# A change to a kernel

A Trainium2 kernel in Tile. Each change is traced through the code before it is run; then its result is given, and at the end why.

## The inputs

From the reference program:

~~~python
D_MODEL = 1024
BATCH = 1
SEQ = 2048
DEPTH = 1
CHUNK = 64
N_LEFT_CHUNKS = 8
A_HEADS = 8
A_HEAD_DIM = 64
A_WIDTH = A_HEADS * A_HEAD_DIM
REL_CLIP = 128
R_HEADS = 8
R_KEY_DIM = 64
R_VAL_DIM = 128
R_QK_WIDTH = R_HEADS * R_KEY_DIM
R_V_WIDTH = R_HEADS * R_VAL_DIM
ROPE_BASE = 10000.0
NORM_EPS = 1e-6
GN_EPS = 1e-5
NEG_INF = -1e30
IN_SPLITS = (A_WIDTH, A_WIDTH, A_WIDTH, A_WIDTH, R_QK_WIDTH, R_QK_WIDTH, R_V_WIDTH, R_V_WIDTH, D_MODEL, D_MODEL)
IN_WIDTH = 4 * A_WIDTH + 2 * R_QK_WIDTH + 2 * R_V_WIDTH + 2 * D_MODEL
kernel_name = "hybrid_chunk_attn_retention_gated"
_drawn_inputs = setup_inputs
def setup_inputs(seed: int = 0) -> dict:
    key = jax.random.key(seed)
    ks = jax.random.split(key, 10)
    x = jax.random.normal(ks[0], (BATCH, SEQ, D_MODEL), jnp.float32)
    norm_gain = 1.0 + 0.01 * jax.random.normal(ks[1], (DEPTH, D_MODEL), jnp.float32)
    w_in = jax.random.normal(ks[2], (DEPTH, D_MODEL, IN_WIDTH), jnp.float32) * D_MODEL ** -0.5
    rel_bias = 0.5 * jax.random.normal(ks[3], (DEPTH, A_HEADS, 2 * REL_CLIP + 1), jnp.float32)
    gn_gain = 1.0 + 0.01 * jax.random.normal(ks[4], (DEPTH, R_V_WIDTH), jnp.float32)
    w_out_attn = jax.random.normal(ks[5], (DEPTH, A_WIDTH, D_MODEL), jnp.float32) * A_WIDTH ** -0.5
    w_out_ret = jax.random.normal(ks[6], (DEPTH, R_V_WIDTH, D_MODEL), jnp.float32) * R_V_WIDTH ** -0.5
    w_out = jax.random.normal(ks[7], (DEPTH, D_MODEL, D_MODEL), jnp.float32) * D_MODEL ** -0.5
    final_gain = 1.0 + 0.01 * jax.random.normal(ks[8], (D_MODEL,), jnp.float32)
    return {"x": x, "norm_gain": norm_gain, "w_in": w_in, "rel_bias": rel_bias,
            "gn_gain": gn_gain, "w_out_attn": w_out_attn, "w_out_ret": w_out_ret,
            "w_out": w_out, "final_gain": final_gain}
def setup_inputs(seed=0):
    import zlib
    import numpy as np
    out = dict(_drawn_inputs(seed))
    spreads = {}
    factors = {'norm_gain': 7.951, 'rel_bias': 5.108, 'gn_gain': 8.0, 'final_gain': 5.996}
    for name, (base, spread) in spreads.items():
        noise = np.random.default_rng([zlib.crc32(name.encode()), seed]).standard_normal(out[name].shape)
        drawn = base * np.exp(spread * noise) if base else spread * noise
        out[name] = __import__('jax').numpy.asarray(drawn.astype(out[name].dtype))
    for name, factor in factors.items():
        out[name] = (out[name] * factor).astype(out[name].dtype)
    return out
~~~

## The kernel

This version passes the check below. Parts that the changes do not touch are left out, as marked.

~~~python
from collections import deque
from contextlib import ExitStack
import numpy as np
import concourse.bass as bass
import concourse.tile as tile
from concourse import mybir
from concourse._compat import with_exitstack
from concourse.masks import make_identity
F32 = mybir.dt.float32
F32R = mybir.dt.float32r
BF16 = mybir.dt.bfloat16
I32 = mybir.dt.int32
# ... lines 13 to 17 left out
P = 128
# ... lines 19 to 24 left out
B = 512
NB = SEQ // B
T = 256
WIN = 640
ROPE_BASE = 10000.0
NORM_EPS = 1e-6
GN_EPS = 1e-5
MASK = 1e30
RSQRT_MAGIC = 1597463007.0
C_QA, C_KA, C_VA, C_GA = 0, 512, 1024, 1536
# ... lines 35 to 41 stand in the diff
PARTS = 8
RAWS = 3
SUMS = 3
LO_LAG = 4
CS = 6
E_PROJ = 23
E_ATT = 16
E_RET = 22
E_MRG = 23
# ... lines 51 to 80 left out
):
    nc = tc.nc
    gammas = [1.0 - 2.0 ** (-5.0 - h) for h in range(HEADS)]
    const = ctx.enter_context(tc.tile_pool(name="const", bufs=1))
    res = ctx.enter_context(tc.tile_pool(name="res", bufs=1))
    wp = ctx.enter_context(tc.tile_pool(name="wp", bufs=1))
    small = ctx.enter_context(tc.tile_pool(name="small", bufs=4))
# ... lines 88 to 91 left out
    def r32(ap):
        return ap.bitcast(F32)
    def ACC(name):
        return ps_acc.tile([P, 512], F32, tag="acc", name=name)
    def C(name, dt=F32):
        return wp.tile([P, 512], dt, tag="c", bufs=CS, name=name)
    def E(name, dt=F32, shape=(P, 512)):
        return epool[0].tile(list(shape), dt, tag="e", name=name)
    def TR(name):
        return xpool[0].tile([P, 512], F32, tag="tr", name=name)
    def D(name, shape, dt=F32):
        return dram.tile(list(shape), dt, name=name)
# ... lines 104 to 112 left out
    class Ordered:
# ... lines 114 to 129 left out
    ng = const.tile([P, 8], F32, name="ng")
# ... lines 131 to 133 left out
    R = [
# ... lines 135 to 173 left out
    def split(dst_h, dst_l, src, eng=None):
        act.copy(dst_h, src)
        (eng or dve).tensor_tensor(dst_l, src, r32(dst_h), ALU.subtract)
    PRODUCTS = [(0, "b11", "x"), (4, "t2", "y"), (5, "t3", "v"), (1, "b21", "x"),
                (3, "t1", "z"), (2, "t4", "w"), (6, "b22", "z")]
    def to_parts(m, k, t, eng=None):
        split(R[m][0][:, k, :], R[m][1][:, k, :], t, eng)
# ... lines 181 to 192 left out
    def emit(at=0):
# ... lines 194 to 197 left out
    def put(lag, dst, src):
        later(lag, lambda: dma(dst, src))
# ... lines 200 to 204 left out
    class Chunk:
        def __init__(self, job, c):
            self.job, self.c = job, c
            self.raw, self.parts, self.b = None, {}, None
            self.ps, self.started, self.done, self.got = {}, set(), set(), {}
        def load(self, js=None):
            self.raw = self.raw or []
            for j in range(self.job.kh) if js is None else js:
                raw = wp.tile([P, 4, T], F32, tag="raw", bufs=RAWS, name=f"raw_{self.job.name}_{self.c}_{j}")
                (dma if self.job.resident else act.dma_start)(raw, self.job.stream(self.c, j))
                self.raw.append(raw)
# ... lines 216 to 221 left out
        def make(self, key, src, eng):
            name = f"{self.job.name}_{self.c}_{key}"
            ws = [wp.tile([P, 4, P], F32R, tag="p", bufs=PARTS, name=f"w{i}_{name}") for i in "hl"]
            wh, wl = (self.shaped(w) for w in ws)
            act.copy(wh, src)
            soon(LO_LAG if strict[0] else 0, lambda: eng.tensor_tensor(wl, src, r32(wh), ALU.subtract))
            self.parts[key] = ws
        def matmuls(self, o, ws, rs, start, stop):
            for k in range(4):
                mm = lambda a, b, first, last: pe.matmul(
                    o, a[:, k, :], b[:, k, :], start=first, stop=last, skip_group_check=True
                )
                mm(ws[0], rs[0], start and k == 0, False)
                mm(ws[0], rs[1], False, False)
                mm(ws[1], rs[0], False, stop and k == 3)
                if k < 3:
                    yield True
        def bank(self, name):
            if name not in self.ps:
                two_pools = self.job.name == "out" and name in ("z", "w")
                self.ps[name] = (TR if two_pools else ACC)(f"ps_{self.job.name}_{self.c}_{name}")
            return self.ps[name]
    SUMS_OF = (("t1", "b12", "b11"), ("t2", "b22", "t1"), ("t3", "b12", "b22"), ("t4", "b21", "t2"))
    SUM_AT = {
        "p": {0: ("t1", "t2"), 4: ("t3",), 3: ("t4",)},
        "g": {0: ("t1", "t2"), 2: ("t3",), 6: ("t4",)},
        "f": {0: ("t1", "t2"), 2: ("t3",), 6: ("t4",)},
        "first": {0: ("t1",), 3: ("t2",), 2: ("t3",), 5: ("t4",)},
        "second": {1: ("t1", "t2"), 2: ("t3",), 5: ("t4",)},
# ... lines 251 to 256 stand in the diff
        def sum(self, dst, one, two, ring=None):
            b = self.b
            if dst in b:
                return
            name = f"{dst}_{self.job.name}_{self.c}"
            t = wp.tile([P, 4, P], F32, tag="t", bufs=SUMS, name=name) if ring is None else \
                ring(name).rearrange("p (k c) -> p k c", k=4)
            b[dst] = self.shaped(t)
            pool.tensor_tensor(b[dst], b[one], b[two], ALU.subtract)
        def before(self):
            def load(q):
                self.got[q] = self.job.before(self.c, *q)
            last = self.job.orders[self.c] == "l"
            for k, q in enumerate(((1, 1), (1, 0), (0, 1), (0, 0)) if last else ((0, 0), (1, 1), (1, 0), (0, 1))):
                later(1 + 3 * k, lambda q=q: load(q))
# ... lines 272 to 282 stand in the diff
            for s in SUMS_OF:
                if s[0] == PRODUCTS[n][1]:
                    self.sum(*s)
            late = pool if n in self.job.lo_pool else dve
            self.make(n, self.b[PRODUCTS[n][1]], late)
        def product(self, n):
            job = self.job
            m, _, bank = PRODUCTS[n]
            o = self.bank(bank)
            first = bank not in self.started
            self.started.add(bank)
            yield from self.matmuls(o, self.parts.pop(n), R[m], first, True)
            name = f"{job.name}_{self.c}"
            ps, done = self.ps, self.done
            done.add(n)
            if n == 0:
                self.u2 = C(f"u2_{name}")
                act.copy(self.u2, ps["x"])
            elif n == 1:
                dve.tensor_tensor(self.u2, ps["y"], self.u2, ALU.add)
            elif n == 2:
                self.u3 = C(f"u3_{name}")
                dve.tensor_tensor(self.u3, ps["v"], self.u2, ALU.add)
            elif n == 3:
                job.epilogue(self.c, 0, 0, ps["x"], True)
            elif n == 6:
                dve.tensor_tensor(self.u2, ps["z"], self.u2, ALU.add)
                job.epilogue(self.c, 0, 1, self.u2, False)
            if n in (2, 4) and {2, 4} <= done:
                c22 = C(f"c22_{name}")
                dve.tensor_tensor(c22, ps["z"], self.u3, ALU.add)
                job.epilogue(self.c, 1, 1, c22, False)
            if n in (2, 4, 5) and {2, 4, 5} <= done:
                dve.tensor_tensor(self.u3, ps["w"], self.u3, ALU.add)
                job.epilogue(self.c, 1, 0, self.u3, False)
    class Plain(Chunk):
# ... lines 319 to 321 left out
        def prepare(self, n):
            c, i, j = self.at(n)
            if i == 0:
                self.make((c, j), self.half(j, c), dve)
        def product(self, n):
            job = self.job
            c, i, j = self.at(n)
            ws = self.parts[c, j] if i == 0 else self.parts.pop((c, j))
            o = self.bank((c, i))
            yield from self.matmuls(o, ws, R[job.resident[i, j]], j == 0, j == job.kh - 1)
            if j == job.kh - 1:
                job.epilogue(self.c, i, c, o, self.got.pop((c, i)))
# ... lines 334 to 339 stand in the diff
            self.resident, self.lo_pool, self.before, self.front = resident, lo_pool, before, front
# ... lines 341 to 358 stand in the diff
            self.size = 4 * len(self.seq)
    ready = [0]
    seq = []
    def prime(n):
        while ready[0] < min(n, len(seq)):
            _, ch, k = seq[ready[0]]
            ch.prepare(k)
            ready[0] += 1
            if ahead[0] and strict[0] and ready[0] + 1 < len(seq):
                _, ch, k = seq[ready[0] + 1]
                if isinstance(ch, Strassen):
                    ch.sums(k)
    def dense(jobs):
        chunks = [ch for job in jobs for ch in job.chunks]
        following = dict(zip(chunks, chunks[1:]))
        starts = [k for k, (job, ch, n) in enumerate(seq) if isinstance(ch, Plain) and ch.at(n)[2] == 0]
        count, begins = {}, {}
        for at, (job, ch, n) in enumerate(seq):
            if isinstance(ch, Strassen):
                begins.setdefault(ch, at)
        sooner = {at - lead: (ch, [j]) for ch, at in begins.items() for j, lead in enumerate(RAW_LEADS)}
        one, two_, three = jobs[2].chunks[:3]
        for ch in (one, two_, three):
            for lead in RAW_LEADS:
                sooner.pop(begins[ch] - lead)
        two_.raw, three.raw = [], []
        at = begins[one]
        sooner[at - 9], sooner[at - 6] = (one, [0]), (one, [1])
        first_out = jobs[-1].chunks[0]
        at = begins[first_out]
# ... lines 389 to 391 left out
        operands = {begins[ch] - 2: ch for ch in begins if ch.job.before}
        for at, (job, ch, n) in enumerate(seq):
            free[0] = job.name[0] == "g"
            count[ch] = count.get(ch, 0) + 1
            if at in sooner:
                ch2, js = sooner[at]
                if ch2.raw is None or js[0]:
                    len(ch2.raw or ()) == js[0] and ch2.load(js)
            if count[ch] == job.when + 1 and ch in following and following[ch].raw is None:
                following[ch].load()
            prime(at + ahead[0] + 1)
            while starts and starts[0] <= at + job.lead:
                _, ch2, n2 = seq[starts.pop(0)]
# ... lines 405 to 407 left out
            for _ in ch.product(n):
                yield True
                free[0] = job.name[0] == "g"
            for fn in hooks.get((job.name, ch.c, n), ()):
                fn()
            yield True
    def step():
# ... lines 415 to 417 left out
        going = next(stream[0], None) is not None
# ... lines 419 to 427 left out
    def run_to(n):
        while steps[0] < n and step():
            pass
    def deviation(ss, rs, y, tmp, v):
        dve.scalar_tensor_tensor(v, ss[:, :, 0], DM * NORM_EPS, ss[:, :, 1], ALU.add, ALU.add)
        dve.tensor_scalar(tmp.bitcast(I32), v.bitcast(I32), 1, None, ALU.logical_shift_right)
        dve.tensor_scalar(y.bitcast(I32), tmp.bitcast(I32), -1.0, RSQRT_MAGIC, ALU.mult, ALU.add)
        for n in range(3):
            dve.scalar_tensor_tensor(tmp, y, -0.5, v, ALU.mult, ALU.mult)
            dve.tensor_tensor(tmp, tmp, y, ALU.mult)
            dve.scalar_tensor_tensor(rs if n == 2 else y, tmp, 1.5, y, ALU.add, ALU.mult)
    def start_up():
        nc.scalar.dma_start(ng, norm_gain.rearrange("o (k p) -> p (o k)", p=P))
        act.mul(ng, ng, DM ** 0.5)
        ch = jobs[0].chunks[:2]
        xa, xb = ([[E(f"x{i}_{t}_{f}") for f in range(2)] for t in range(4)] for i in "ab")
        junks = [C(f"junk_{k}") for k in range(2)]
        raws = [wp.tile([P, 4, T], F32, tag="raw", bufs=RAWS, name=f"raw_f{n}") for n in range(3)]
        for c in jobs[0].chunks[:3]:
            c.raw = []
        left, right = slice(0, P), slice(P, T)
        ch[0].b = {"b11": raws[0][:, :, left], "b12": raws[0][:, :, right],
                   "b21": raws[1][:, :, left], "b22": raws[1][:, :, right]}
        ch[1].b = {"b11": raws[2][:, :, left], "b12": raws[2][:, :, right]}
        def rows(xs, tok, t):
            for f in range(2):
                dma(xs[t][f], x[0, tok + t * P:tok + (t + 1) * P, 512 * f:512 * f + 512])
        def quarter(c, key):
            j, h = int(key[1]) - 1, int(key[2]) - 1
            dma(ch[c].b[key], w_cols(w_in, jobs[0].cols[c], 2, j)[:, :, h * P:(h + 1) * P])
        ss = {i: small.tile([P, 4, 2], F32, tag="ss", bufs=2, name=f"ss_{i}") for i in "ab"}
        nn = {i: [small.tile([P, 4], F32, tag=f"n{v}", bufs=2, name=f"n{v}_{i}") for v in range(4)] for i in "ab"}
        def squares(xs, i, t, on_dve=False):
            for f in range(2):
                junk = junks[on_dve].bitcast(BF16)[:, 512 * f:512 * f + 512]
                if on_dve:
                    dve.tensor_tensor_reduce(
                        junk, xs[t][f], xs[t][f], 1.0, 0.0, ALU.mult, ALU.add, ss[i][:, t, f:f + 1]
                    )
                else:
                    act.activation(junk, xs[t][f], AF.Square, accum_out=ss[i][:, t, f:f + 1])
        def chain(i, t0, t1):
            deviation(ss[i][:, t0:t1], *(n[:, t0:t1] for n in nn[i]))
        def scale(xs, i, t, f, on_act=False):
            r = nn[i][0][:, t:t + 1]
            if on_act:
                act.mul(xs[t][f], xs[t][f], r)
            else:
                dve.tensor_scalar(xs[t][f], xs[t][f], r, None, ALU.mult)
        def turn(ps, k, xs, f, ts=range(4)):
            for t in ts:
                pe.transpose(ps[:, t * P:(t + 1) * P], xs[t][f][:, k * P:(k + 1) * P], ident)
        def hi(m, k, ps, g):
            act.activation(R[m][0][:, k, :], ps, AF.Copy, scale=ng[:, g:g + 1])
        def lo(m, k, ps, g):
# ... lines 483 to 496 stand in the diff
                squares(xa, "a", t)
            if t0:
                prime(1)
            chain("a", t0, t0 + 2)
            for t in (t0, t0 + 1):
                scale(xa, "a", t, 0, t == 3)
            for k in range(4):
                turn(ps[k], k, xa, 0, (t0, t0 + 1))
            if not t0:
                for t in (0, 1):
                    scale(xa, "a", t, 1)
        squares(xb, "b", 0)
        squares(xb, "b", 1, True)
        for k in range(4):
            hi(0, k, ps[k], k)
            lo(0, k, ps[k], k)
# ... lines 513 to 610 stand in the diff
        def norm(t):
            xs = [E(f"xn_{t}_{f}") for f in range(2)]
            for f in range(2):
                dma(xs[f], x[0, 2 * B + t * P:2 * B + (t + 1) * P, 512 * f:512 * f + 512])
            def squares(f):
                act.activation(xs[f], xs[f], AF.Square, accum_out=ss[:, t, f:f + 1])
            for f in range(2):
                later(10 + 3 * f, lambda f=f: squares(f))
        def chain():
            tiny = TR("tiny")
            y = tiny[:, 0:8]
            tmp, v = (small.tile([P, 8], F32, tag=f"{n}8", bufs=1, name=f"{n}8") for n in "tv")
            deviation(ss, rs, y, tmp, v)
        for t in range(8):
            later(at + 14 * t, lambda t=t: norm(t))
        later(at + 14 * 8 + 12, chain)
        def piece(k):
            tiles = {}
            def fetch(i, f):
                a = tiles[i, f] = E(f"xs_{k}_{i}_{f}", shape=(P, 4, P))
                rows = x[0, (2 + i) * B:(3 + i) * B, 512 * f + k * P:512 * f + (k + 1) * P]
                dma(a, rows.rearrange("(t p) c -> p t c", p=P))
                later(8, lambda: scale(i, f))
            def scale(i, f):
# ... lines 635 to 637 left out
                later(6, lambda: turn(i, f))
            def turn(i, f):
                a = tiles[i, f]
                ps = TR(f"pst_{k}_{i}_{f}")
                for t in range(4):
                    pe.transpose(ps[:, t * P:(t + 1) * P], a[:, t, :], ident)
                a = tiles[i, f] = a.rearrange("p t c -> p (t c)")
                later(1, lambda: act.activation(a, ps, AF.Copy, scale=ng[:, 4 * f + k:4 * f + k + 1]))
            def store(m, t, lag):
                put(lag + 4, cscr[m][k], t)
            def first():
                s1 = tiles["s1"] = E(f"s1_{k}")
                pool.tensor_tensor(s1, tiles[1, 0], tiles[1, 1], ALU.add)
                store(2, tiles[1, 1], 2)
                store(3, s1, 4)
            def second():
                a11 = tiles[0, 0]
                s2 = tiles["s2"] = E(f"s2_{k}")
                dve.tensor_tensor(s2, tiles["s1"], a11, ALU.subtract)
                dve.tensor_tensor(tiles[1, 0], tiles[1, 0], a11, ALU.subtract)
                store(0, a11, 2)
                store(4, s2, 4)
                store(5, tiles[1, 0], 4)
            def third():
                a12 = tiles[0, 1]
                s4 = E(f"s4_{k}")
                pool.tensor_tensor(s4, a12, tiles["s2"], ALU.subtract)
                store(1, a12, 2)
                store(6, s4, 4)
# ... lines 667 to 675 left out
    def refill(m, k, src, lag, low=None):
        wh, wl = R[m][0][:, k, :], R[m][1][:, k, :]
        dma(r32(wl), src)
        later(lag, lambda: act.copy(wh, r32(wl)))
        later(lag + 2, lambda: (low or dve).tensor_tensor(wl, r32(wl), r32(wh), ALU.subtract))
    def reload(n):
        m, at = PRODUCTS[n][0], LAST.index(n)
# ... lines 683 to 685 left out
    def w_cols(w, col, n, j):
        rows = w.shape[1] // n
# ... lines 688 to 699 left out
    def two(name, shape=(P, 512)):
# ... lines 701 to 750 left out
        for t, src in zip(tables[kind, cc, b], two_):
            dma(t, src[:, b * B:(b + 1) * B])
    firsts = {}
    def ep_rotated(kind):
        def epilogue(cc, b, j, src, ps):
            a = plain(src, ps, f"x{kind}_{cc}_{b}_{j}")
            if (kind, cc, b) not in firsts:
                firsts[kind, cc, b] = j, a
                return
            j0, a0 = firsts.pop((kind, cc, b))
            xs = [a, a0] if j0 else [a0, a]
            c, s = tables.pop((kind, cc, b))
            nm = f"{kind}_{cc}_{b}"
            ts = [E(f"t{n}_{nm}") for n in range(2)]
            def cross(n):
                dve.tensor_tensor(ts[n], xs[1 - n], s, ALU.mult)
            def own(n):
                dve.tensor_tensor(xs[n], xs[n], c, ALU.mult)
            def both(n):
                dve.tensor_tensor(xs[n], xs[n], ts[n], ALU.add if n else ALU.subtract)
            late = 0 if b % 2 else ROT_LATE
            for n in range(2):
                later(late + 1 + n, lambda n=n: cross(n))
                later(late + 3 + 2 * n, lambda n=n: own(n))
                later(late + 4 + 2 * n, lambda n=n: both(n))
            (keys if kind == "k" else queries)(cc, b, xs, nm, late)
        return epilogue
    def parted(xs, nm, at, eng, dst):
        ws = {}
# ... lines 780 to 782 left out
        def low(n):
            eng.tensor_tensor(ws[n][1], xs[n], r32(ws[n][0]), ALU.subtract)
            for i in range(2):
                put(PUT, dst(i, n), halves(ws[n][i]))
# ... lines 787 to 791 left out
    def keys(cc, b, xs, nm, late):
        parted(xs, nm, late + 9, pool, lambda i, h: r32(krscr[cc][b][:, i, :, :, h]).rearrange("u i c t -> (i c) u t"))
        def turn(u):
            pk = TR(f"trkr_{nm}_{u}")
            v = pk.rearrange("p (t i c h) -> p t h i c", t=2, i=4, h=2)
            for t in range(2):
                for h in range(2):
                    pe.transpose(v[:, t, h], xs[h][:, (2 * u + t) * P:(2 * u + t + 1) * P], ident)
            pk = pk.rearrange("p (t i d) -> p i t d", t=2, i=4)
            kt = []
            def high(n):
                kt.append(E(f"kdt_{nm}_{u}_{n}", F32R, (P, 2, 2, P)))
                act.copy(kt[n][:, :, :, 0:HD], pk[:, 2 * n:2 * n + 2])
            def low(n):
                dve.tensor_tensor(
                    kt[n][:, :, :, HD:P], pk[:, 2 * n:2 * n + 2], r32(kt[n][:, :, :, 0:HD]), ALU.subtract
                )
                put(PUT, r32(kdscr[2 * cc + n][b][:, u]), r32(kt[n]).rearrange("p i t c -> p i (t c)"))
            for n in range(2):
                later(2 + n, lambda n=n: high(n))
                later(5 + n, lambda n=n: low(n))
        for u in range(2):
            later(late + 15 + 4 * u, lambda u=u: turn(u))
    def ep_vr(cc, b, j, src, ps):
        h = 2 * cc + j
        nm = f"{b}_{h}"
        v = plain(src, ps, f"vrt_{nm}")
        def rest():
# ... lines 820 to 824 left out
            def centred():
                dve.tensor_reduce(sm, pv, AX.X, ALU.add)
                dve.scalar_tensor_tensor(
                    vc, sm.unsqueeze(2).broadcast_to([P, 4, DV]), -1.0 / DV, pv, ALU.mult, ALU.add,
                )
            def high():
                vv.extend(two(f"vr_{nm}", (P, 4, DV)))
                act.copy(vv[0], vc)
            def low():
                pool.tensor_tensor(vv[1], vc, r32(vv[0]), ALU.subtract)
# ... lines 835 to 840 left out
    def ep_gate(dst, silu):
        def epilogue(cc, b, j, src, ps):
            nm = f"g_{steps[0]}_{b}_{cc}_{j}"
            g = C(nm) if ps or silu else src
            def squashed():
                act.activation(g, src, AF.Tanh, scale=0.5)
                if silu:
                    soon(1, lambda: dve.scalar_tensor_tensor(g, g, 1.0, src, ALU.add, ALU.mult))
            if ps:
                squashed()
            else:
                soon(1, squashed)
            put(8, dst[2 * cc + j][b], g)
        return epilogue
    def projection(name, s, kinds, lo_pool=(), front=0):
        cols = [col + T * cc for col, _, cc in kinds]
        def epilogue(c, i, j, src, ps):
            kinds[c][1](kinds[c][2], 2 * s + i, j, src, ps)
# ... lines 859 to 865 stand in the diff
        job.paired = [col in (C_KR, C_QR) for col, _, _ in kinds]
        return job
    QA, KA, VA, KR, QR, VR = (
        [(col, ep, cc) for cc in range(n)]
        for col, ep, n in ((C_QA, ep_qa, 2), (C_KA, ep_ka, 2), (C_VA, ep_va, 2),
                           (C_KR, ep_rotated("k"), 2), (C_QR, ep_rotated("q"), 2), (C_VR, ep_vr, 4))
    )
    QKV = [QA[0], KA[0], KR[0], VA[0], VR[0], QR[0], KA[1], VR[1], KR[1], QA[1], VR[2], QR[1], VA[1], VR[3]]
# ... lines 874 to 880 left out
    def finish_yr(h, b, m, lead, hold=0):
# ... lines 882 to 884 left out
        dma(r, rsscr[b // 2][8 * b + h].rearrange("(o d) -> o d", o=1).broadcast_to([P, B]))
# ... lines 886 to 889 left out
        if m is None:
            put(lead + 8, yrscr[h], a)
            return
        wh, wl = (w[:, h % 4, :] for w in R[m])
        at = max(lead + 5, hold - steps[0])
        later(at, lambda: act.copy(wh, a))
        later(at + 2, lambda: dve.tensor_tensor(wl, a, r32(wh), ALU.subtract))
# ... lines 897 to 899 left out
    def before_ba(s):
        def load(c, i, j):
            d, b = 2 * c + j, 2 * s + i
            g = C(f"ga_{d}_{b}")
            dma(g, mascr[d][b])
            return g
        return load
    def ep_ba(s):
        def epilogue(c, i, j, ps, g):
            dve.scalar_tensor_tensor(g, g, 1.0, ps, ALU.add, ALU.mult)
            put(4, tascr[2 * c + j][2 * s + i], g)
        return epilogue
    def before_br(s):
        def load(c, i, j):
            d, b = 2 * c + j, 2 * s + i
            g, ta = C(f"gr_{d}_{b}"), C(f"ta_{d}_{b}")
            dma(g, mrscr[d][b])
            dma(ta, tascr[d][b])
            return g, ta
        return load
    def ep_br(s):
        def epilogue(c, i, j, ps, got):
            g, ta = got
            dve.scalar_tensor_tensor(g, g, 1.0, ps, ALU.add, ALU.mult)
            pool.tensor_tensor(g, g, ta, ALU.add)
            put(7, mxscr[2 * s + i][2 * c + j], g)
        return epilogue
    wo = {}
    def fill_wo(k):
# ... lines 929 to 933 left out
        s2, s3, s4 = (E(f"ws{n}_{k}") for n in (2, 3, 4))
        wo[4, k], wo[5, k], wo[2, k], wo[6, k] = s2, s3, a[1, 1], s4
        def place(m, t, eng):
            later(1, lambda: act.copy(R[m][0][:, k, :], t))
            later(3, lambda: eng.tensor_tensor(R[m][1][:, k, :], t, r32(R[m][0][:, k, :]), ALU.subtract))
        def sums():
            dve.tensor_tensor(s3, a[1, 0], a[0, 0], ALU.subtract)
# ... lines 941 to 959 left out
    rows_out, tiny = {}, []
# ... lines 961 to 968 left out
    def ep_out(c, i, j, src, ps):
# ... lines 970 to 973 left out
        tiles, fs = rows_out[c]
# ... lines 975 to 977 left out
        def squares():
            junk = E(f"jk_{t}_{i}", BF16)
            act.activation(junk, xr, AF.Square, scale=DM ** -0.5, accum_out=fs[:, j, i:i + 1])
            pool.tensor_tensor(fg, xr, fg, ALU.mult)
            tiles[j, i] = fg
            if len(tiles) == 4:
                finish()
        def finish():
# ... lines 986 to 997 left out
            def scaled(j, f):
# ... lines 999 to 1003 left out
                dst = out[0, (2 * c + j) * P:(2 * c + j + 1) * P, 512 * f:512 * f + 512]
# ... lines 1005 to 1015 left out
    def attention(s, sbp, ps_wide):
# ... lines 1017 to 1027 left out
        def load_q(h, b, un):
            q = E(f"qa_{h}_{b}_{un}", F32R, (P, 2, T))
            rows = qascr[h // 2][b][64 * (h % 2):64 * (h % 2) + 64, un]
# ... lines 1031 to 1050 left out
        def soft(h, b, un, a):
            t = 2 * un + a
            nm = f"{h}_{b}_{t}"
            if b > 0:
                s0 = (0, 640, 256, 896)[t]
                c0 = 512 - t * P
                parts = [(0, c0, kts[h, b - 1], t * P), (c0, WIN, kts[h, b], 0)]
                w = WIN
            else:
                s0 = 512 * a
                w = (t + 1) * P
                parts = [(0, w, kts[h, b], 0)]
# ... lines 1063 to 1087 left out
        def weighted(h, b, un, pr2):
            nk = 6 if b > 0 else 2 * un + 2
            lo = [0, 1] if b > 0 else [0, 0]
            hi = [nk - 1, nk]
            o = po[:, un * 256:(un + 1) * 256]
            for gr in range(nk // 2):
                js = [2 * gr + 1, 2 * gr] if gr in (0, nk // 2 - 1) else [2 * gr, 2 * gr + 1]
                tp = ACC(f"tp_{h}_{b}_{un}_{gr}")
                ok, none, parts = [], [], []
# ... lines 1097 to 1108 left out
                def part(which, gr=gr, tp=tp, none=none, parts=parts, c0=c0, c1=c1):
# ... lines 1110 to 1117 left out
                def product(gr=gr, js=js, parts=parts):
                    for n, j in enumerate(js):
                        k = 2 * un + j if b > 0 else j + 4
                        v4 = vts[h, b - 1 + k // 4][:, k % 4, :]
                        for i, t in enumerate(parts):
                            pe.matmul(
                                o, v4, t[:, 256 * n:256 * n + 256],
                                start=(gr == 0 and n == 0 and i == 0),
                                stop=(gr == nk // 2 - 1 and n == 1 and i == 1),
                            )
                    if gr == nk // 2 - 1:
                        later(1, out_)
# ... lines 1130 to 1149 left out
        for m in range(len(units) + 1):
            if m < len(units):
                h, b, un = units[m]
                if m + 1 < len(units):
                    h2, b2, un2 = units[m + 1]
# ... lines 1155 to 1177 left out
    def retention(s, ps_ret):
# ... lines 1179 to 1183 left out
        tiles, values, dms = {}, {}, {}
# ... lines 1185 to 1347 left out
        parts = {items[0]: scores(*items[0])}
        fill(RET_FILL)
        parts[items[1]] = scores(*items[1])
        fill(RET_FILL * 2)
        for n, (p, st, i) in enumerate(items):
# ... lines 1353 to 1363 left out
            output(p, st, i, parts.pop((p, st, i)), ops)
            if i == 1:
                pend = evacuate(p, st, ops)
            if n + 2 < len(items):
                parts[items[n + 2]] = scores(*items[n + 2])
# ... lines 1369 to 1376 left out
        chain = [
            lambda: dve.tensor_scalar(var, ssq, 1.0 / DV, GN_EPS, ALU.mult, ALU.add),
            lambda: dve.tensor_scalar(tmp.bitcast(I32), var.bitcast(I32), 1, None, ALU.logical_shift_right),
            lambda: dve.tensor_scalar(y.bitcast(I32), tmp.bitcast(I32), -1.0, RSQRT_MAGIC, ALU.mult, ALU.add),
        ]
        for _ in range(3):
            chain += [
                lambda: dve.scalar_tensor_tensor(tmp, y, -0.5, var, ALU.mult, ALU.mult),
                lambda: dve.tensor_tensor(tmp, tmp, y, ALU.mult),
                lambda: dve.scalar_tensor_tensor(y, tmp, 1.5, y, ALU.add, ALU.mult),
            ]
        chain.append(lambda: dma(rsscr[s], y))
        for n, fn in enumerate(chain):
            later(1 + n, fn)
        fill(len(chain))
    st = open_phase("proj0", E_PROJ, 4)
    jobs = [
        projection("p0", 0, QKV, front=2),
        projection("g0", 0, GATES, (2, 5)),
        projection("p1", 1, QKV, front=2),
# ... lines 1397 to 1399 left out
    RYR = [{(0, 0): 6, (0, 1): 1, (1, 0): 3, (1, 1): 0}, {(0, 0): 4, (0, 1): 5, (1, 0): 2, (1, 1): 6}]
    for s in range(2):
        jobs.append(Job(f"ba{s}", 4, w_stream(w_out_attn, [T * c for c in range(4)], 1), ep_ba(s),
                        kh=1, resident=RYA[s], before=before_ba(s)))
    for s in range(2):
        jobs.append(Job(f"br{s}", 4, w_stream(w_out_ret, [T * c for c in range(4)]), ep_br(s),
                        resident=RYR[s], before=before_br(s)))
    jobs.append(Job("out", 8, mx_stream, ep_out, (2, 5), before=before_out))
    end, at = {}, 0
    for j in jobs:
        at += j.size
        end[j.name] = at
    def hook(name, c, n, fn):
        hooks.setdefault((name, c, n), []).append(fn)
    for n in range(7):
        hook("g0", 13, n, lambda n=n: reload(n))
    hook("g1", 13, 0, lambda: fill_ya(0, 0, 0))
    hook("g1", 13, 1, lambda: fill_ya(0, 1, 4))
    for j in range(2):
        hook("g1", 13, 6, lambda j=j: later(66 * j, lambda: fill_yr(j, RYR[0][0, j])))
    for i in range(2):
        hook("ba0", 1 + i, 0, lambda i=i: fill_ya(1, i, RYA[1][i, 0]))
    for k in range(4):
        hook("br1", *divmod(1 + 6 * k, 8), lambda k=k: fill_wo(k))
    hook("br1", 3, 2, lambda: strict.__setitem__(0, True))
    for n, m in ((4, 4), (5, 5), (6, 2), (7, 6)):
        hook("br1", 3, n, lambda n=n, m=m: place_wo(m, *((1, 1) if n < 6 else (n - 4, 2))))
    stream = [dense(jobs)]
# ... lines 1428 to 1434 stand in the diff
        oh = E("oh", shape=(P, NOH))
        ext = E("ext", shape=(HEADS, 257))
        held = E("held", shape=(HEADS, 511))
        dma(oh, onehot[:, 0:NOH])
        dma(ext, rel_rev)
        dma(gn, gn_gain.rearrange("o (k p) -> p (o k)", p=P))
        dma(flip, onehot[:, NOH + 32:NOH + 32 + P])
        def rest():
            dve.tensor_copy(ohr, oh)
            dve.tensor_scalar(ext, ext, -1.0, None, ALU.mult)
            dve.tensor_copy(held, ext[:, 0:1].broadcast_to([HEADS, 511]))
            put(3, escr[:, 511:768], ext)
# ... lines 1447 to 1453 stand in the diff
            with tc.tile_pool(name=f"ps_wide{s}", bufs=1, space=PSUM, reuse_waits="tile") as ps_wide:
                attention(s, sbp, ps_wide)
                flush()
        st.close()
        st = open_phase(f"ret{s}", E_RET)
        with tc.tile_pool(name=f"ps_ret{s}", bufs=1, space=PSUM, reuse_waits="tile") as ps_ret:
            retention(s, ps_ret)
            flush()
        return st
    run_to(end["p0"] + TR_LATER + 4)
# ... lines 1464 to 1471 left out
    ch = jobs[2].chunks[1]
    ch.b = {}
    for key in ("b11", "b12", "b21", "b22"):
        ch.b[key] = E(f"{key}_p1", shape=(P, 4, P))
        j, h = int(key[1]) - 1, int(key[2]) - 1
        dma(ch.b[key], w_cols(w_in, jobs[2].cols[1], 2, j)[:, :, h * P:(h + 1) * P])
    run_to(end["g0"])
    for h in range(HEADS):
        later(10 + 44 * h, lambda h=h: finish_yr(h, 0, None, 18))
    run_to(end["p1"] + TR_LATER + 4)
# ... lines 1482 to 1489 left out
    for s, (first, every, of) in enumerate((YR_0, YR_1)):
# ... lines 1491 to 1550 left out
~~~

## The check

Each version is built for the chip and then run in the instruction-level simulator with its race detector on. The run must end, and the outputs must be finite and agree with the reference within bounds. A version can fail by a data race, a semaphore race, a deadlock, NaN or inf, wrong values, a read of memory that it has not written, or a refusal by the build. The simulator fills memory that was never written with NaN and refuses most reads of bytes that still belong to an earlier tile. Tile gives a tile its slot at its first write; tiles of one tag take their slots in the order in which the code first writes them, while other ready work may be reordered; a deadlock over slots is found when the kernel is built.

## Change 1, to the kernel above

~~~diff
--- before.py
+++ after.py
@@ -35,7 +35,7 @@
 C_QR, C_KR, C_VR, C_GR = 2048, 2560, 3072, 4096
 C_MA, C_MR = 5120, 6144
 ORDERS = {"p": (0, 4, 1, 2, 3, 5, 6), "g": (0, 1, 3, 2, 4, 5, 6)}
-FRONT = (0, 3, 5, 1, 2, 4, 6)
+ORDERS["h"] = (0, 3, 5, 1, 2, 4, 6)
 ORDERS["f"] = LAST = (0, 3, 1, 2, 4, 5, 6)
 ORDERS["s"], ORDERS["o"], ORDERS["l"] = (0, 4, 3, 1, 2, 5, 6), (0, 4, 1, 2, 3, 5, 6), (0, 4, 1, 2, 5, 6, 3)
 AHEAD = 3
@@ -251,6 +251,7 @@
         "s": {0: ("t1",), 3: ("t2",), 1: ("t3",), 2: ("t4",)},
         "o": {0: ("t1", "t2"), 4: ("t3",), 3: ("t4",)},
         "l": {0: ("t1", "t2"), 4: ("t3",), 2: ("t4",)},
+        "h": {0: ("t1", "t2", "t3"), 3: ("t4",)},
         "loose": {0: ("t1", "t2", "t3"), 3: ("t4",)},
     }
     class Strassen(Chunk):
@@ -272,11 +273,10 @@
         def sums(self, n):
             if self.b is None and len(self.raw or ()) == 2:
                 self.b = {f"b{j + 1}{c + 1}": self.half(j, c) for j in range(2) for c in range(2)}
-            if self.c < self.job.front and self.job.name == "p0":
-                return
             for s in SUMS_OF:
                 if s[0] in SUM_AT[self.job.orders[self.c] if strict[0] else "loose"].get(n, ()):
-                    early = self.c >= self.job.front or self.c == 0 and s[0] != "t4"
+                    early = (self.c >= self.job.front or self.c == 0 and s[0] != "t4") and (
+                        self.job.orders[self.c] != "h" or s[0] != "t3")
                     self.sum(*s, None if early else E)
         def prepare(self, n):
             self.sums(n)
@@ -334,6 +334,23 @@
         def before(self, n):
             c, i, _ = self.at(n)
             self.got[c, i] = self.job.before(self.c, i, c)
+    class Front(Chunk):
+        def prepare(self, n):
+            i, j, c = n
+            if i:
+                return
+            m, slot = (5, 3)[j], 2 * self.c + c
+            ws = [R[m][part][:, slot, :].rearrange("p (k c) -> p k c", k=4) for part in range(2)]
+            src = self.b[f"b{j + 1}{c + 1}"]
+            act.copy(ws[0], src)
+            dve.tensor_tensor(ws[1], src, r32(ws[0]), ALU.subtract)
+            self.parts[j, c] = ws
+        def product(self, n):
+            i, j, c = n
+            o = self.bank((i, c))
+            yield from self.matmuls(o, self.parts[j, c], R[((0, 1), (6, 2))[i][j]], j == 0, j == 1)
+            if j:
+                self.job.epilogue(self.c, i, c, o, True)
     class Job:
         def __init__(self, name, n, stream, epilogue, lo_pool=(), kh=2, resident=None, before=None, front=0):
             self.name, self.kh, self.stream, self.epilogue = name, kh, stream, epilogue
@@ -341,18 +358,23 @@
             self.paired = [False] * n
             self.when = 0 if not resident else 2 * (kh - 1)
             self.lead = 1 if not resident else kh
-            self.chunks = [(Plain if resident else Strassen)(self, c) for c in range(n)]
+            kind = lambda c: Plain if resident else Front if name == "p0" and c < front else Strassen
+            self.chunks = [kind(c)(self, c) for c in range(n)]
             per = range(4 * kh) if resident else ORDERS[name[0]]
             self.orders = [name[0]] * n
             if name == "g0":
                 self.orders[-1] = "f"
+            if name == "p0":
+                self.orders[front] = "h"
             if name == "p1":
                 self.orders[:2] = "first", "second"
             if name == "out":
                 self.orders[0], self.orders[-1] = "s", "l"
             seq = [(c, k) for c in range(front, n) for k in (per if resident else ORDERS[self.orders[c]])]
             if front:
-                seq[:0] = [(c, n) for n in (LAST if name == "p1" else FRONT) for c in range(front)]
+                seq[:0] = [(c, n) for n in LAST for c in range(front)] if name == "p1" else [
+                    (c, (i, j, h)) for i in range(2) for j in range(2) for c in range(front) for h in range(2)
+                ]
                 if name == "p1":
                     seq[1], seq[2] = seq[2], seq[1]
             self.seq = [(self.chunks[c], n) for c, n in seq]
@@ -483,14 +505,19 @@
             dve.scalar_tensor_tensor(
                 R[m][1][:, k, :], ps, ng[:, g:g + 1], r32(R[m][0][:, k, :]), ALU.mult, ALU.subtract
             )
+        for i in range(2):
+            ch[1].b[f"b2{i + 1}"] = E(f"b2{i + 1}", shape=(P, 4, P))
         for t in range(4):
             rows(xa, 0, t)
-        quarter(0, "b11")
+        for c in range(2):
+            quarter(c, "b11")
+            quarter(c, "b12")
         rows(xb, B, 0)
         rows(xb, B, 1)
-        quarter(1, "b11")
-        quarter(0, "b21")
-        rows(xb, B, 2)
+        for c in range(2):
+            quarter(c, "b21")
+            quarter(c, "b22")
+            rows(xb, B, 2 + c)
         ps = [TR(f"pa0_{k}") for k in range(4)]
         for t0 in (0, 2):
             for t in (t0, t0 + 1):
@@ -513,98 +540,75 @@
             if k < 2:
                 scale(xa, "a", 2 + k, 1)
         prime(2)
+        run_to(4)
         a11 = [E(f"a11_{k}") for k in range(4)]
         for k in range(4):
             act.activation(a11[k], ps[k], AF.Copy, scale=ng[:, k:k + 1])
-        run_to(4)
-        prime(3)
+        prime(4)
+        run_to(8)
         ps = [TR(f"pa1_{k}") for k in range(4)]
         for k in range(4):
             turn(ps[k], k, xa, 1)
+        squares(xb, "b", 2, True)
+        squares(xb, "b", 3)
+        chain("b", 0, 4)
+        for k in range(4):
             hi(1, k, ps[k], 4 + k)
             lo(1, k, ps[k], 4 + k)
+        prime(6)
         a12 = [E(f"a12_{k}") for k in range(4)]
-        for i in range(2):
-            ch[1].b[f"b2{i + 1}"] = E(f"b2{i + 1}", shape=(P, 4, P))
-        quarter(1, "b21")
-        rows(xb, B, 3)
-        for c in range(2):
-            quarter(c, "b12")
-            quarter(c, "b22")
-        run_to(8)
-        prime(4)
-        a21 = [E(f"a21_{k}") for k in range(4)]
-        squares(xb, "b", 3)
-        squares(xb, "b", 2, True)
-        tiny = ACC("tiny")
-        nn["b"][1] = tiny[:, 0:4]
-        chain("b", 0, 4)
-        for k in range(4):
-            act.activation(a12[k], ps[k], AF.Copy, scale=ng[:, 4 + k:5 + k])
-        for f in (1, 0):
+        run_to(16)
+        for f in (0, 1):
             for t in range(4):
                 scale(xb, "b", t, f, t % 2)
-        run_to(12)
-        for dst in (0, 1, 3):
-            ch[0].sum(*SUMS_OF[dst])
-        prime(5)
-        run_to(16)
-        p22 = [TR(f"p22_{k}") for k in range(4)]
-        p21 = {}
-        def other(k):
-            p21[k] = ACC(f"p21_{k}")
-            turn(p21[k], k, xb, 0)
-        for k in range(4):
-            turn(p22[k], k, xb, 1)
-            hi(2, k, p22[k], 4 + k)
-            lo(2, k, p22[k], 4 + k)
+        prime(8)
+        for k in range(4):
+            act.activation(a12[k], ps[k], AF.Copy, scale=ng[:, 4 + k:5 + k])
+        run_to(24)
+        ps = [TR(f"p21_{k}") for k in range(4)]
+        for k in range(4):
+            turn(ps[k], k, xb, 0)
+        for k in range(4):
+            hi(6, k, ps[k], k)
+            lo(6, k, ps[k], k)
+            if k == 1:
+                run_to(28)
+        run_to(32)
+        a21 = [E(f"a21_{k}") for k in range(4)]
         s3 = [E(f"s3_{k}") for k in range(4)]
-        s2 = a11
-        def combine(k):
-            g, g2 = ng[:, k:k + 1], ng[:, 4 + k:5 + k]
-            act.activation(a21[k], p21[k], AF.Copy, scale=g)
-            dve.scalar_tensor_tensor(s3[k], p21[k], g, a11[k], ALU.mult, ALU.subtract)
-            dve.scalar_tensor_tensor(s2[k], p22[k], g2, s3[k], ALU.mult, ALU.add)
-        other(0)
-        other(1)
-        run_to(20)
-        for dst in (0, 1, 3):
-            ch[1].sum(*SUMS_OF[dst], E)
-        prime(6)
-        combine(0)
-        combine(1)
-        other(2)
-        other(3)
-        to_parts(4, 0, s2[0])
-        to_parts(4, 1, s2[1])
-        prime(7)
-        for k in (2, 3):
-            combine(k)
+        for k in range(4):
+            act.activation(a21[k], ps[k], AF.Copy, scale=ng[:, k:k + 1])
+            dve.scalar_tensor_tensor(s3[k], ps[k], ng[:, k:k + 1], a11[k], ALU.mult, ALU.subtract)
+        run_to(36)
+        ps = [TR(f"p22_{k}") for k in range(4)]
+        for k in range(4):
+            turn(ps[k], k, xb, 1)
+        for k in range(4):
+            hi(2, k, ps[k], 4 + k)
+            lo(2, k, ps[k], 4 + k)
+        run_to(48)
+        s2, s1, s4 = a11, a21, a12
+        for k in range(4):
+            dve.scalar_tensor_tensor(s2[k], ps[k], ng[:, 4 + k:5 + k], s3[k], ALU.mult, ALU.add)
+            pool.tensor_tensor(s4[k], a12[k], s2[k], ALU.subtract)
+        for k in range(4):
+            dve.scalar_tensor_tensor(s1[k], ps[k], ng[:, 4 + k:5 + k], a21[k], ALU.mult, ALU.add)
             to_parts(4, k, s2[k])
-        run_to(24)
-        prime(8)
-        for c in range(2):
-            ch[c].sum(*SUMS_OF[2], E)
-        prime(9)
+        run_to(52)
+        prime(17)
         for k in range(4):
             to_parts(5, k, s3[k])
-        s1 = a21
-        for k in range(4):
-            dve.scalar_tensor_tensor(s1[k], p22[k], ng[:, 4 + k:5 + k], a21[k], ALU.mult, ALU.add)
-        prime(10)
-        run_to(32)
-        prime(11)
+        run_to(56)
+        prime(18)
+        for k in range(2):
+            to_parts(6, k, s4[k])
+        run_to(60)
+        for k in range(2, 4):
+            to_parts(6, k, s4[k])
+        run_to(64)
+        prime(19)
         for k in range(4):
             to_parts(3, k, s1[k])
-        prime(12)
-        for k in range(4):
-            dve.tensor_tensor(s2[k], a12[k], s2[k], ALU.subtract)
-        run_to(36)
-        prime(13)
-        for k in range(4):
-            to_parts(6, k, s2[k])
-        run_to(40)
-        prime(14)
     def second_half(at):
         ss = small.tile([P, 8, 2], F32, tag="ss8", bufs=1, name="ss8")
         rs = small.tile([P, 8], F32, tag="rs8", bufs=1, name="rs8")
@@ -859,7 +863,7 @@
         for c, (col, _, cc) in enumerate(kinds):
             if col in (C_KR, C_QR):
                 kind = "k" if col == C_KR else "q"
-                for n, i in ((4, 1), (5, 0)):
+                for n, i in ((4, 1), (5, 0)) if (name, c) != ("p0", front) else ((5, 1), (2, 0)):
                     hooks[name, c, n] = [lambda a=(kind, cc, 2 * s + i): load_tables(*a)]
         job = Job(name, len(kinds), w_stream(w_in, cols), epilogue, lo_pool, front=front)
         job.cols = cols
@@ -1428,7 +1432,7 @@
     seq.extend((job, ch, n) for job in jobs for ch, n in job.seq)
     for j in (jobs[0], jobs[2]):
         for i in range(2):
-            hook(j.name, i, 1 if j is jobs[2] else 2, lambda j=j, i=i: j.chunks[2].load([i]))
+            hook(j.name, i, 1 if j is jobs[2] else (0, 1, 1), lambda j=j, i=i: j.chunks[2].load([i]))
     start_up()
     ahead[0] = AHEAD
     def tables_():
@@ -1447,7 +1451,7 @@
             put(3, escr[:, 0:511], held)
         later(10, rest)
     later(14, tables_)
-    second_half(24)
+    second_half(8)
     def heads(s):
         st = open_phase(f"att{s}", E_ATT)
         with tc.tile_pool(name=f"sbp{s}", bufs=1, reuse_waits="tile") as sbp:
~~~

### Trace

1. The hunks in order.
 - `FRONT` becomes `ORDERS["h"]`, and `SUM_AT` gains "h".
 - `sums` loses its early return for p0; `t3` of an "h" chunk goes to the `E` ring.
 - A new class `Front` makes plain 2x2x2 products for p0 chunks 0 and 1. Their weights sit in R[5] and R[3], with `acc` banks keyed (i, c).
 - `Job` picks `Front`, gives chunk 2 of p0 the order "h", and changes the head of `seq`.
 - `start_up` reorders the loads, drops `tiny = ACC`, and fills R[0], R[1], R[6] (A21), R[2], then R[4], R[5], R[6], R[3] at new steps.
 - The table hooks of p0 chunk 2 move to n = 5 and 2. The raw hook key becomes (0, 1, 1). `second_half(24)` becomes 8.

2. Sequence. The comprehension gives i, j, chunk, h: indices 0-3 are (i0,j0), 4-7 (i0,j1), 8-11 (i1,j0), 12-15 (i1,j1). `matmuls` yields three times and `dense` once more, so a product is 4 steps and Front ends at step 64. Chunk 2 follows with 0,3,5,1,2,4,6 at indices 16-22. `size = 4 * len(self.seq)` follows the new length, so `end` moves too.

3. Algebra. Product (i,j,c) uses `R[((0, 1), (6, 2))[i][j]]`, which is A11, A12, A21, A22, with weights `b{j+1}{c+1}`, start at j = 0 and stop at j = 1. The epilogue call `(self.c, i, c, o, True)` matches `epilogue(c, i, j, src, ps)`. The first kinds are QA[0] and KA[0], neither paired, so skipping `half` and `shaped` does no harm.

4. Are weights or blocks overwritten before their last read?
 - R[5] holds the j=0 weights at slots 2*c + h = 0..3, last read at index 11, step 48. `to_parts(5, ...)` is after `run_to(52)`.
 - R[3] is last read at index 15, step 64; `to_parts(3, ...)` follows `run_to(64)`.
 - R[6] as A21 is filled after `run_to(24)`, with the second pair after `run_to(28)`. It is read from step 32 to 48, and rewritten with s4 after 56.
 - R[2] is filled after `run_to(36)` and first read at step 48. R[1] is filled after `run_to(8)` and first read at 16.
 - R[4] is written after 48 and first read at index 19, step 76. R[5] is next read at index 20, R[3] at 21, R[6] at 22.
 Every write precedes its readers in code and follows the older readers, so the tracked dependencies give the right data.

5. The Strassen operands. s3 = p21*g - a11 = A21-A11; s2 = p22*g2 + s3, written into a11 after s3 read it; s4 = a12 - s2 on pool, SBUF only; s1 = p22*g2 + a21. Each VectorE instruction has one PSUM tensor input, as the Trainium skill's PSUM page requires. The products 4:t2, 5:t3, 3:t1, 6:b22 receive the same quantities as before.

6. Is every weight quarter loaded before `prepare`? `quarter(c, "b11")`, `b12`, `b21` and `b22` run for both c before any `prime`. The tiles behind `ch[1].b["b21"]` and `b22` are made before those calls. `prime(1)` and `prime(2)` cover indices 0-1, `prime(4)` 2-3, `prime(6)` and `prime(8)` the rest. For i = 1 `prepare` returns and `self.parts[j, c]` is still present, since nothing pops it.

7. PSUM slots. Front keeps four `acc` banks open, (0,0) and (0,1) of two chunks. The phase is opened with 4, and `tr` also holds four at a time. Index 8 needs a slot, and index 4 already called its epilogue with `ps` true. Later slots fall free at indices 5, 6 and 7 likewise. Chunk 2 opens x, w, y, v, z; x is evacuated at n = 3 before v and z open, so four suffice. For `tr`, pa0 is last read by a11 before pa1; pa1 by a12 before p21; p21 by a21/s3 before p22. The epilogue bodies of QA and KA are left out.

8. The `e` ring has 23 slots. At a11: four xa halves, eight xb, two weight quarters and four a11 make 18. At a21/s3, just before p22: xb f=1 4, a11 4, a12 4, a21 4, s3 4 = 20; the quarters were consumed at indices 6-7. After the p22 transposes it is 16. Can the last of the 20 block the release? The p22 transposes need the p21 banks, freed by a21 and s3, whose slots are counted in the 20 of 23, with xb f=0 freed by the p21 transposes. No cycle appears, though hidden epilogues share the remaining slots.

9. Chunk 2 sums. `strict` is set true by a hook in br1, so the "loose" row applies here: t1, t2, t3 at n = 0, t4 at n = 3. With t3 in `E`, the `t` ring holds t1, t2, t4, exactly `SUMS` = 3. They are consumed at indices 21, 19 and 18, before chunk 3 is prepared at 23. The `p` ring: `prime(17)` to `prime(19)` make three pairs and `prime(at + ahead[0] + 1)` at 16 adds a fourth, 8 tiles, equal to `PARTS`.

10. Raw loads. The hook for chunk 0 fires after index 5 and for chunk 1 after index 7. By then raws 0, 1 and 2 were all prepared (indices 0-1, 4-5, 2-3). `c.raw = []` stops `following` from loading again. Could `sooner` add a third tile? Only a second lead of 9 or 10 would fall between the two hooks; `RAW_LEADS` is left out. If it does not, `len(raw) == 2` builds `b` at `prime(17)`, after step 52.

11. Tables. In order h, n = 4 is where {2, 4, 5} closes, so both (1,1) and (1,0) come there and pop the i=1 tables; n = 6 pops the i=0 ones. The new hooks load i=1 after n=5 (index 18) and i=0 after n=2 (index 20), both before the pops. The old keys would have loaded too late here. The `c` ring itself: u2, u3 and c22 are three of 6. Which ring holds the tables is left out; in `c` they would make seven.

12. Timing of the second half. Old start_up ended at step 40, plus 24 is 64; the new one is 64 + 8 = 72. p0 has grown by two products, 8 steps, so the distance to `end["p0"]` is unchanged. `tables_` shifts by 24 steps but still comes early in p0. The `tiny` removed from `acc` is replaced by the `small` tile `nn["b"][1]`, which exists and has the right shape.

13. `dense`: `starts` tests `Plain`, and `Front` derives from `Chunk`, so `at(n)` is never called on tuples. `begins` simply lacks Front chunks, whose `sooner` entries would have been negative. No printed line still names `FRONT`.

14. Weighing. The riskiest new access is the reuse of R[3] and R[5] as weight store; `run_to(64)` before `to_parts(3, ...)` and `run_to(52)` before `to_parts(5, ...)` close it. What remains is slot pressure through unseen epilogues, tables and `RAW_LEADS`. No printed line leads to a fault, so a pass is expected.

Verdict before the run: it passes the check (chance of passing: 81 in 100).

### Result

The version passed the check.

## Why change 1 passed

A near version deadlocked:

~~~text
DeadlockException: Deadlock detected!
Tile t3_p0_2_1081 (needed by I-1082, InstTensorTensor from kernel.py::119) is waiting for a slot of tag 't' of pool 'wp' (bufs=3); all of that tag's slots are held by t1_p0_2_958, t2_p0_2_960, t4_p0_2_990.
Tile raw_p0_3_1_1024 (needed by I-1025, InstDMACopy from kernel.py::119) is waiting for a slot of tag 'raw' of pool 'wp' (bufs=3); all of that tag's slots are held by raw_p0_2_0_750, raw_p0_2_1_816, raw_p0_3_0_1000.
If the tiles on a line above must be live at the same time, raise bufs= for their tag or give some of them another tag.
  line 1550, in kernel: with tile.TileContext(nc) as tc:
~~~

From that version to this one:

~~~diff
--- before.py
+++ after.py
@@ -252,5 +252,5 @@
         "o": {0: ("t1", "t2"), 4: ("t3",), 3: ("t4",)},
         "l": {0: ("t1", "t2"), 4: ("t3",), 2: ("t4",)},
-        "h": {0: ("t1", "t2"), 3: ("t4",)},
+        "h": {0: ("t1", "t2", "t3"), 3: ("t4",)},
         "loose": {0: ("t1", "t2", "t3"), 3: ("t4",)},
     }
@@ -276,5 +276,6 @@
             for s in SUMS_OF:
                 if s[0] in SUM_AT[self.job.orders[self.c] if strict[0] else "loose"].get(n, ()):
-                    early = self.c >= self.job.front or self.c == 0 and s[0] != "t4"
+                    early = (self.c >= self.job.front or self.c == 0 and s[0] != "t4") and (
+                        self.job.orders[self.c] != "h" or s[0] != "t3")
                     self.sum(*s, None if early else E)
         def prepare(self, n):
~~~

The tightest place is the sums of chunk 2 of `p0`. In order "h" (0, 3, 5, 1, 2, 4, 6) their readers are t4 at n = 5, t2 at n = 1, t3 at n = 2 and t1 at n = 4. All four are wanted, but `SUMS = 3`.

The near version left t3 out of the n = 0 entry, so it was made in `prepare(2)`, after t4 (tile ids 990, then 1081), in tag 't'. t3 reads b12 from `raw_p0_2_0`. `raw_p0_3_1` needs a raw slot, and `raw_p0_2_0` is the one t3 would free; `raw_p0_2_1` stays needed for b22 at n = 6. The message shows both waits. Likely, work queued behind the stalled load, I-1025, held back the readers of t2 and t4; it names no such link.

The passing version writes t3 at n = 0, before t4, and `self.job.orders[self.c] != "h" or s[0] != "t3"` puts it in `E`. Tag 't' then holds only t1, t2 and t4, and b12 is read early. Moving the row alone (not run) would leave t1, t2, t3 in 't' with t4 behind them, though t4's reader comes first. The rule used here, that slots of one tag go in order of first write, comes from the checker's rules; the message shows only which tiles wait and which hold the slots.

On a chip. No chip run of this version is shown, and a pass in the simulator leaves that open.

The trace in hindsight. The forecast was right. Step 9 decided it: t3 in `E` leaves t1, t2, t4, "exactly `SUMS` = 3".

Step 9 is false in 'so the "loose" row applies here'. Under that row the near version would have made t3 at n = 0, before t4; its ids show t4 (990) before t3 (1081), so the strict "h" row ruled. Both rows agree in the passing version, which hid the error.

Step 10 covered chunk 2's raw tiles but not those of chunk 3, the second half of the reported wait. Step 11 overstates in 'The old keys would have loaded too late here': that holds for i=1, whose old hook fires after n = 4, but the old i=0 hook fires after n = 5 (index 18), before the pop at n = 6. Steps 7, 8, 10 and 11 rested on left-out epilogues, `RAW_LEADS` and table rings, and step 13's "would have been negative" on the unseen leads. The pass settles those doubts for the simulator.

To carry over. When a chunk's product order changes, list each sum's write and last read against the ring's slots, and check that the sum reading a raw tile last is made before the next chunk's raw load needs that slot.
